# A change to a kernel

A Trainium2 kernel in raw Bass. Each change is traced through the code before it is run; then its result is given, and at the end why.

## The inputs

From the reference program:

~~~python
D_MODEL = 1024
BATCH = 1
SEQ = 128
DEPTH = 2
DEC_BATCH = 1
DEC_SEQ = 256
PAST_LEN = 128
GRID_W = 64
HEAD_DIM = 64
N_Q_HEADS = 8
N_KV_HEADS = 2
GROUP = N_Q_HEADS // N_KV_HEADS
ATT_W = N_Q_HEADS * HEAD_DIM
KV_W = N_KV_HEADS * HEAD_DIM
N_FREQ = HEAD_DIM // 4
ROPE_THETA = 10000.0
CONV_W = 512
POOL_W = 512
POOL_SIZES = (2, 4, 8, 16)
POOL_GROUPS = 4
POOL_GC = POOL_W // POOL_GROUPS
N_BRANCH = 4
BRANCH_W = 512
D_FF = -(-(8 * D_MODEL) // (3 * 256)) * 256
BLOCK = 128
WINDOW = 128
EPS = 1e-6
NEG = -1e30
kernel_name = "hybrid_diffusion_prefix_trunk_step"
_drawn_inputs = setup_inputs
def setup_inputs(seed: int = 0) -> dict:
    key = jax.random.key(seed)
    ks = jax.random.split(key, 32)
    n = lambda k, s, sc: jax.random.normal(k, s, jnp.float32) * sc
    n_in = 2 * ATT_W + 4 * KV_W + 3 * CONV_W + POOL_W + N_BRANCH * D_MODEL
    cshape = (DEC_BATCH, DEPTH, PAST_LEN, N_KV_HEADS, HEAD_DIM)
    return {
        'x_prompt': n(ks[0], (BATCH, SEQ, D_MODEL), 1.0),
        'x_sample': n(ks[1], (DEC_BATCH, DEC_SEQ, D_MODEL), 1.0),
        'cache_k_attn': n(ks[2], cshape, 1.0),
        'cache_v_attn': n(ks[3], cshape, 1.0),
        'cache_k_win': n(ks[4], cshape, 1.0),
        'cache_v_win': n(ks[5], cshape, 1.0),
        'c': n(ks[6], (DEC_BATCH, D_MODEL), 1.0),
        'c_ctx': n(ks[7], (D_MODEL,), 1.0),
        'w_mod': n(ks[8], (DEPTH, D_MODEL, 6 * D_MODEL), 0.5 * D_MODEL ** -0.5),
        'b_mod': n(ks[9], (DEPTH, 6 * D_MODEL), 0.01),
        'g_mix': 1.0 + n(ks[10], (DEPTH, D_MODEL), 0.02),
        'g_ffn': 1.0 + n(ks[11], (DEPTH, D_MODEL), 0.02),
        'w_in': n(ks[12], (DEPTH, D_MODEL, n_in), D_MODEL ** -0.5),
        'gq_attn': 1.0 + n(ks[13], (DEPTH, HEAD_DIM), 0.02),
        'gk_attn': 1.0 + n(ks[14], (DEPTH, HEAD_DIM), 0.02),
        'gq_win': 1.0 + n(ks[15], (DEPTH, HEAD_DIM), 0.02),
        'gk_win': 1.0 + n(ks[16], (DEPTH, HEAD_DIM), 0.02),
        'sink_win': n(ks[17], (DEPTH, N_Q_HEADS), 0.5),
        'conv_w': n(ks[18], (DEPTH, 3, CONV_W), 3 ** -0.5),
        'pool_w': n(ks[19], (DEPTH, POOL_GROUPS, POOL_GC, POOL_GC), POOL_GC ** -0.5),
        'pool_scale': 1.0 + n(ks[20], (DEPTH, POOL_W), 0.1),
        'w_branch': n(ks[21], (DEPTH, N_BRANCH, BRANCH_W, D_MODEL), BRANCH_W ** -0.5),
        'w_out': n(ks[22], (DEPTH, D_MODEL, D_MODEL), D_MODEL ** -0.5),
        'w_gate_up': n(ks[23], (DEPTH, D_MODEL, 2 * D_FF), D_MODEL ** -0.5),
        'w_down': n(ks[24], (DEPTH, D_FF, D_MODEL), D_FF ** -0.5),
    }
def setup_inputs(seed=0):
    import zlib
    import numpy as np
    out = dict(_drawn_inputs(seed))
    spreads = {}
    factors = {'cache_k_attn': 6.536,
     'cache_v_attn': 5.238,
     'cache_k_win': 5.266,
     'cache_v_win': 4.307,
     'b_mod': 3.164,
     'g_mix': 2.835,
     'g_ffn': 7.342,
     'gq_attn': 8.0,
     'gk_attn': 2.848,
     'gq_win': 8.0,
     'gk_win': 2.725,
     'sink_win': 8.0,
     'pool_scale': 2.87}
    for name, (base, spread) in spreads.items():
        noise = np.random.default_rng([zlib.crc32(name.encode()), seed]).standard_normal(out[name].shape)
        drawn = base * np.exp(spread * noise) if base else spread * noise
        out[name] = __import__('jax').numpy.asarray(drawn.astype(out[name].dtype))
    for name, factor in factors.items():
        out[name] = (out[name] * factor).astype(out[name].dtype)
    return out
~~~

## The kernel

This version passes the check below. Parts that the changes do not touch are left out, as marked.

~~~python
from contextlib import ExitStack
import numpy as np
import concourse.bass as bass
import concourse.mybir as mybir
P = 128
F32 = mybir.dt.float32
F32R = mybir.dt.float32r
ALU = mybir.AluOpType
ACT = mybir.ActivationFunctionType
AXX = mybir.AxisListType.X
DEPTH = 2
D = 1024
DC = D // P
T_LAT, T_CTX = 256, 128
T = T_LAT + T_CTX
TT = T // P
PAST = 128
HD = 64
NQ, NKV = 8, 2
# ... lines 20 to 26 left out
D_FF = -(-(8 * D) // (3 * 256)) * 256
FC = D_FF // P
EPS = 1e-6
NEG = -1e30
SCALE = HD ** -0.5
# ... lines 32 to 36 left out
LOOKAHEAD = 3
RING = 4
SLAB = 2048
LAT, CTX = slice(0, T_LAT), slice(T_LAT, T)
V_BMOD, V_GMIX, V_GFFN, V_CONV, V_PSC, V_GAIN = 0, 48, 56, 64, 76, 80
# ... lines 42 to 45 left out
K_HEAD, K_SEL, K_MEAN, K_EDGE = 1024, 1026, 1028, 1029
# ... lines 47 to 76 left out
def plan():
    units, slab_of = [], []
    def add(kind, indices, K, slab):
# ... lines 80 to 86 stand in the diff
        for s in range(2):
            add("norm", (2 + 4 * m + 2 * s, 3 + 4 * m + 2 * s), DC, ("pair", c0 + P * s))
    for s in range(2):
        for kind, c0 in (("u", C_U), ("gb", C_GB), ("gc", C_GC), ("pv", C_PV)):
            add(kind, (2 * s, 2 * s + 1), DC, ("in", c0 + 2 * P * s))
    for b, branch in enumerate((1, 3, 0, 2)):
# ... lines 93 to 99 stand in the diff
        add("a", (2 * s, 2 * s + 1), DC, ("gu", 2 * P * s))
        add("b", (2 * s, 2 * s + 1), DC, ("gu", D_FF + 2 * P * s))
    for s in range(4):
        k0 = 0
        for q, K in enumerate((6, 6, 5, 5)):
# ... lines 105 to 108 left out
    base = {}
    for n, u in enumerate(units):
        base.setdefault(u["kind"], n)
    U = len(units)
    hooks = [[] for _ in range(U)]
# ... lines 114 to 123 left out
    P0, G0 = base["u"], base["gate"]
# ... lines 125 to 144 left out
    done = k = 0
    for n in n_attn:
        done += units[n]["K"]
        while k < len(steps) and (k + 0.5) * weight / len(steps) <= done:
# ... lines 149 to 186 stand in the diff
N_F, N_D = BASE["a"], BASE["down"]
assert U % RING == 0 and S % RING == 0
class Signal:
    def __init__(self, sem, per_layer, before=0, step=1):
        self.sem, self.per_layer, self.before, self.step = sem, per_layer, before, step
    def __call__(self, l, k):
        return self.sem, (l * self.per_layer + (k + self.before + 1)) * self.step
class Steps:
    def __init__(self, sem, sizes, name):
        self.sem, self.sizes, self.name = sem, sizes, name
# ... lines 197 to 205 left out
        what, n, offset = self.marks.pop()
# ... lines 207 to 209 left out
def program(nc, io, sizes):
    with ExitStack() as ctx:
        base = (nc.sbuf_base + 63) // 64 * 64
        top = base
        def place(name, shape, dt=F32, at=None):
            nonlocal top
            size = 4 * int(np.prod(shape[1:]))
            size = (size + 31) // 32 * 32
            if at is None:
                at, top = top, top + size
            place.end = at + size
            return nc.alloc_sbuf_tensor_at(name, shape, dt, offset=at)
        raw = place("raw", [P, RING, SLAB])
# ... lines 223 to 227 left out
        G = top
# ... lines 229 to 232 left out
        Z = G + 2 * 16 * T * 4
# ... lines 234 to 257 left out
        nx = place("nx", [P, 4, T], at=Z)
        nf = place("nf", [P, 4, T], at=place.end)
# ... lines 260 to 285 stand in the diff
        exponent = place("exponent", [P, 1])
        assert top <= nc.sbuf_usable_end, (top, nc.sbuf_usable_end)
# ... lines 288 to 294 left out
        bank = psum("bank", [P, RING, 512])
        sc = psum("sc", [P, 2, 512])
        tr = psum("tr", [P, 2, 512])
# ... lines 298 to 303 stand in the diff
        q_stat = signal("q_stat", 10)
        q_bcast = signal("q_bcast", 10)
        v_turned = signal("v_turned", 2)
        k_turned = signal("k_turned", 2)
        past_turned = signal("past_turned", 2)
# ... lines 309 to 316 stand in the diff
        h_full = signal("h_full", 16)
        h_hi_ready = signal("h_hi_ready", 16)
# ... lines 319 to 321 left out
        past_ready = signal("past_ready", 2)
        exps = signal("exps", 24)
# ... lines 324 to 330 stand in the diff
        pool_hi = signal("pool_hi", 4)
        gate_ready = signal("gate_ready", 32)
# ... lines 333 to 337 left out
        lo_ready = signal("lo_ready", U, before=8)
# ... lines 339 to 345 left out
        v_ready = signal("v_ready", 2)
# ... lines 347 to 353 stand in the diff
        pool_ready = signal("pool_ready", 4)
        pool_split = signal("pool_split", 4)
        merge_done = signal("merge_done", 32)
# ... lines 357 to 359 left out
        ff_split = signal("ff_split", FC)
# ... lines 361 to 365 left out
        x_summed = signal("x_summed", 16, before=8)
# ... lines 367 to 369 left out
        vectors_in = signal("vectors_in", 0, step=16)
        tok_in = signal("tok_in", 0, step=16)
        past_in = signal("past_in", 1, step=16 * 2)
        vals_in = signal("vals_in", 1, step=16 * 2)
        pw_in = signal("pw_in", 1, step=16)
# ... lines 375 to 398 stand in the diff
            if u["shape"] == "pair":
# ... lines 400 to 418 stand in the diff
                def columns(w, c0, n=256, K=DC, r0=0):
                    to = dst[:, 0:K * n].rearrange("p (k c) -> p k c", k=K)
# ... lines 421 to 434 stand in the diff
                    to = dst.rearrange("p (k c) -> p k c", k=DC)
                    c = c0 if per else slice(c0, c0 + 256)
                    load(to[:, 0:4, :], w[:, 0:4, c])
                    load(to[:, 4:8, :], w[:, 4:8, c])
                elif what[0] == "pair":
                    w = io["w_in"][l].rearrange("(k p) c -> p k c", p=P)
                    to = dst.rearrange("p (k g c) -> p k g c", k=DC, g=2)
# ... lines 442 to 450 stand in the diff
                        load(to[:, 2:4, :], w[:, 2:4, c])
# ... lines 452 to 463 left out
                else:
                    _, s4, k0, K = what
                    columns(io["w_down"][l], 256 * s4, K=K, r0=k0)
# ... lines 467 to 472 stand in the diff
            stores = UNITS[N_P + 4]["slab"]
            with sp.Fori(0, DEPTH) as l:
                for s in range(0, a0):
                    if s == stores:
                        for m, name in enumerate(("attn", "win")):
                            sp.wait_ge(*k_out_ready(l, m))
                            sp.dma_start(io["k_" + name][0, l].rearrange("t h c -> t (h c)"), k_out[:, m, :]).then_inc(kv_stored.sem, 16)
# ... lines 480 to 499 left out
        def _(pe):
# ... lines 501 to 534 left out
            def three_units(l, n, chunk_ready):
                for m in range(n, n + 3):
                    pe.wait_ge(*lo_ready(l, m))
                for k in range(DC):
                    pe.wait_ge(*chunk_ready(k))
                    for m in range(n, n + 3):
                        ins = product(out_bank(m), parts(m, k), right_operand(m, k, 0), k == 0, k == DC - 1)
                        if k == DC - 1:
                            ins.then_inc(unit_done.sem, 1)
            def statistics(l, which):
                pe.wait_ge(*x_summed(l, -1 if which == 0 else 7))
                for t in range(TT):
                    ins = pe.matmul(tr[:, 0, t:t + 1], x_acc[:, P * t:P * t + P], const[:, K_MEAN:K_MEAN + 1],
                                    start=True, stop=True)
                ins.then_inc(x_stat.sem, 1)
            def broadcast(l, which):
                pe.wait_ge(*x_rs_ready(l, which))
                for t in range(TT):
# ... lines 553 to 596 stand in the diff
                    pe.matmul(tr[:, 1, 0:T_LAT], const[:, K_PERM:K_PERM + P], q_raw[:, i % 3, LAT], start=True, stop=True)
                    for t in range(TT):
                        ins = pe.matmul(tr[:, 1, T_LAT + 2 * t:T_LAT + 2 * t + 2], q_sq[:, i % 2, P * t:P * t + P],
                                        const[:, K_HEAD:K_HEAD + 2], start=True, stop=True)
                    ins.then_inc(q_stat.sem, 1)
                    reader[1] = q_mixed(l, i)
                elif what == "rnorm":
                    pe.wait_ge(*q_rs_ready(l, i))
                    claim(0)
                    for t in range(TT):
                        for g in range(2):
                            c = 2 * t + g
                            ins = pe.matmul(tr[64 * g:64 * g + 64, 0, P * t:P * t + P],
# ... lines 610 to 650 left out
                elif what == "attn":
# ... lines 652 to 658 left out
                    for b, v in enumerate(tiles):
                        for g in range(2):
                            ins = pe.matmul(tr[64 * g:64 * g + 64, 0, 384:512], vals[:, m, v, 64 * g:64 * g + 64],
                                            prob_t[:, i % 2, g, b, :], start=b == 0, stop=v == tiles[-1])
                    ins.then_inc(attn_out.sem, 1)
                elif what == "pool":
# ... lines 665 to 667 left out
                    for to, at in ((LAT, 16), (CTX, 32 + T_LAT)):
                        ins = pe.matmul(bank[:, n % RING, to], pw[:, i, :], pin[:, i % 2, at:at + to.stop - to.start],
# ... lines 670 to 677 stand in the diff
            pe.wait_ge(*tok_in(0, TT - 1))
            for k in range(DC):
                if k >= RING:
                    pe.wait_ge(*x_ready(0, k - RING - 8))
# ... lines 682 to 688 stand in the diff
                pe.transpose(tr[:, 0, P * l:P * l + NV], vec_raw[:, l, :], const[0:NV, K_ID:K_ID + NV]).then_inc(turned.sem, 1)
                pe.wait_ge(*evicted(0, 2 * l))
                pe.matmul(tr[:, 0, 256 + 4 * l:256 + 4 * l + 4], const[:, K_PERM:K_PERM + P],
# ... lines 692 to 707 stand in the diff
                for n in range(3, N_AC):
# ... lines 709 to 728 left out
                unit(l, N_F + 3)
# ... lines 730 to 739 stand in the diff
                if k >= RING:
                    pe.wait_ge(*evicted(0, 2 * DEPTH + (k - RING)))
                for c in range(4):
                    ins = pe.transpose(bank[:, k % RING, P * c:P * c + P],
                                       x[:, 4 * (k % 2) + c, P * (k // 2):P * (k // 2) + P], ident)
                ins.then_inc(turned.sem, 1)
        @block.scalar
        def _(act):
# ... lines 748 to 754 left out
            def post(l, n, it=0, per=0):
# ... lines 756 to 796 left out
                elif kind == "a":
                    act.activation(ff_t[:, i % 2, :], ps, ACT.Tanh, scale=0.5).then_inc(ff_tanh.sem, 1)
            def square(l, k):
                act.wait_ge(*x_ready(l, k))
# ... lines 801 to 812 stand in the diff
                elif what == "cache":
                    act.wait_ge(*past_turned(l, i))
                    act.copy(keys[:, i, 0:PAST], tr[:, 1, 0:P]).then_inc(past_ready.sem, 1)
                elif what == "scores":
                    act.wait_ge(*max_ready(l, i))
                    if i >= 2:
                        act.wait_ge(*probs_turned(l, i - 2))
                    nk = PAST + T_LAT if i % 3 < 2 else T_CTX
                    for g in range(2):
                        ins = act.activation(prob[:, i % 2, g, 0:nk], sc[:, g, 0:nk], ACT.Exp, scale=SCALE,
                                             bias=s_nm[i % 2][:, g:g + 1], accum_out=s_sum[i % 2][:, g:g + 1])
                    ins.then_inc(exps.sem, 1)
                    if i >= 12:
                        act.activation(s_se, s_sd, ACT.Exp).then_inc(sink_exp.sem, 1)
                elif what == "probsT":
                    act.wait_ge(*probs_turned(l, i))
                    if i >= 2:
                        act.wait_ge(*attn_out(l, i - 2))
                    nb = 3 if i % 3 < 2 else 1
                    act.copy(prob_t[:, i % 2, :, 0:nb, :], tr[:, :, 0:P * nb].rearrange("p g (b q) -> p g b q", b=nb))\
                        .then_inc(probs_t_ready.sem, 1)
                elif what == "attn":
                    m, c, t = i // 12, i % 12 // 3, i % 3
                    act.wait_ge(*attn_out(l, i))
                    act.copy(br_hi[:, 8 + 4 * m + c, P * t:P * t + P], tr[:, 0, 384:512]).then_inc(attn_hi.sem, 1)
                elif what == "conv":
                    act.wait_ge(*conv_ready(l, i))
                    act.copy(br_hi[:, i, LAT], cy[:, i % 2, 0:T_LAT])
                    act.copy(br_hi[:, i, CTX], cy[:, i % 2, T_LAT + 1:T + 1]).then_inc(conv_hi.sem, 1)
                elif what == "poolsplit":
                    act.wait_ge(*pooled(l, i))
                    n = BASE["pv"] + 8 * (i // 2) + i % 2
                    act.activation(br_hi[:, 4 + i, :], bank[:, n % RING, 0:T], ACT.Identity,
                                   scale=vec[:, V_PSC + i:V_PSC + i + 1]).then_inc(pool_hi.sem, 1)
            def norm(l, which):
# ... lines 848 to 852 left out
                for d in range(DC):
                    act.wait_ge(*x_normed(l, 8 * which + d))
                    if d >= 4:
                        act.wait_ge(*h_ready(l, 8 * which + d - 4))
                    for c, part in enumerate((LAT, CTX)):
                        ins = act.activation(nf[:, d % 4, part], nx[:, d % 4, part], ACT.Identity,
                                             scale=gain[:, which, d, c:c + 1], bias=modc[:, shift + d, c:c + 1])
                    ins.then_inc(h_full.sem, 1)
                    if d:
# ... lines 862 to 877 stand in the diff
            for k in range(DC):
                act.wait_ge(*x_ready(0, k - 8))
# ... lines 880 to 888 stand in the diff
                for n in range(0, N_AC):
                    slot(l, n)
                with act.Fori(0, 2) as it:
# ... lines 892 to 899 stand in the diff
                norm(l, 1)
# ... lines 901 to 908 left out
        def _(dve):
# ... lines 910 to 957 left out
            def after_split(l, n, it, per):
# ... lines 959 to 987 left out
                elif kind == "pv":
# ... lines 989 to 1005 left out
                    for at, m in ((16, T_LAT), (32 + T_LAT, T_CTX)):
                        ins = dve.scalar_tensor_tensor(p[:, at:at + m], src[:, at:at + m], 1.0 / w, p[:, at:at + m],
                                                       ALU.mult, ALU.subtract)
                    ins.then_inc(pool_ready.sem, 1)
                elif kind == "proj" and i >= 8:
                    d = i % 8
# ... lines 1012 to 1027 stand in the diff
                    own, other = vec[:, gi:gi + 1], vec[:, gi + 4:gi + 5]
                    dve.wait_ge(*q_stat(l, i))
                    if i >= 2:
                        dve.wait_ge(*q_rs_ready(l, i - 2))
                    dve.tensor_scalar(q_ms[i % 2], tr[:, 1, T_LAT:T_LAT + 6], EPS, None, ALU.add).then_inc(q_ms_ready.sem, 1)
# ... lines 1033 to 1096 left out
                elif what == "poolsplit":
                    n = BASE["pv"] + 8 * (i // 2) + i % 2
                    dve.wait_ge(*pool_hi(l, i))
                    lo_part(br_lo[:, 4 + i, :], bank[:, n % RING, 0:T], br_hi[:, 4 + i, :],
                            vec[:, V_PSC + i:V_PSC + i + 1]).then_inc(pool_split.sem, 1)
            def mean_square(l, which):
                dve.wait_ge(*x_stat(l, which))
# ... lines 1104 to 1110 stand in the diff
                def low(d):
                    dve.wait_ge(*h_hi_ready(l, 8 * which + d))
                    lo_part(h_lo[:, d, :], nf[:, d % 4, :], h_hi[:, d, :]).then_inc(h_ready.sem, 1)
                dve.wait_ge(*x_bcast(l, which))
                for d in range(DC):
                    if d >= 4:
                        dve.wait_ge(*h_full(l, 8 * which + d - 4))
                    dve.tensor_tensor(nx[:, d % 4, :], x[:, d, :], tr[:, 0, 0:T], ALU.mult).then_inc(x_normed.sem, 1)
                    if d >= 2:
                        low(d - 2)
# ... lines 1121 to 1132 stand in the diff
            dve.wait_ge(*cond_tanh(0, 1))
            s = chain.made(dve.scalar_tensor_tensor(cond_t[:, 0, :], cond_t[:, 0, :], 1.0, cond_t[:, 1, :], ALU.add, ALU.mult))
# ... lines 1135 to 1138 left out
            for k in range(DC):
                dve.wait_ge(*turned(0, 1 + k))
                dve.tensor_copy(x[:, k, :], bank[:, k % RING, 0:T]).then_inc(x_ready.sem, 1)
            for l in range(DEPTH):
                dve.wait_ge(*turned(0, 1 + DC + 2 * l))
                dve.tensor_copy(vec_all[:, l, 0:NV], tr[:, 0, P * l:P * l + NV]).then_inc(evicted.sem, 1)
# ... lines 1145 to 1151 stand in the diff
                dve.wait_ge(*vec_ready(l, 0))
                s = chain.made(dve.tensor_scalar(nsink[:, :], sink[:, bass.ds(l, 1), :].rearrange("p a v -> p (a v)"),
# ... lines 1154 to 1161 stand in the diff
                for n in range(0, N_AC):
                    slot(l, n)
# ... lines 1164 to 1190 left out
        def _(pool):
            chain = Steps(pool_step, sizes, "pool")
            def add_square(l, k):
# ... lines 1194 to 1196 left out
                if k % 8 == 1:
                    pool.tensor_tensor(x_acc[:, :], x_sq[:, 0, :], x_sq[:, 1, :], ALU.add).then_inc(x_summed.sem, 2)
                    return
                pool.wait_ge(*x_summed(l, k - 1))
                pool.tensor_tensor(x_acc[:, :], x_acc[:, :], x_sq[:, k % 2, :], ALU.add).then_inc(x_summed.sem, 1)
# ... lines 1202 to 1207 stand in the diff
            with pool.Fori(0, DEPTH) as l:
                rms(l, 0)
# ... lines 1210 to 1230 left out
SHAPES_OUT = {
# ... lines 1232 to 1237 left out
    io = {n: nc.dram_tensor(f"in_{n}", s, F32, kind="ExternalInput").ap() for n, s in shapes.items()}
# ... lines 1239 to 1254 left out
~~~

## The check

Each version is built for the chip and then run in the instruction-level simulator with its race detector on. The run must end, and the outputs must be finite and agree with the reference within bounds. A version can fail by a data race, a semaphore race, a deadlock, NaN or inf, wrong values, a read of memory that it has not written, or a refusal by the build. The simulator fills memory that was never written with NaN and refuses most reads of bytes that still belong to an earlier tile. The race detector takes semaphore waits and drains, with what follows from them, as order. Queue order serves between TensorE's matmuls and transposes, except in the row-tile case below; on another engine it does not order a compute instruction's write after an earlier compute instruction's read, whatever the distance. It also counts as data races, when nothing orders them, two engines on one PSUM bank and 32-partition quadrant, reads included; two matmuls from different row tiles of one tiling mode into one bank and quadrant; and two Pool instructions in which different Q7 cores both read or both write the same 16 partitions, the cores being counted from each operand's start partition. A wait on an engine's compute instruction covers its earlier compute instructions. Most reads of SBUF or PSUM bytes last written under another tensor's name are refused, padding included.

## Change 1, to the kernel above

~~~diff
--- before.py
+++ after.py
@@ -80,7 +80,7 @@
         slab_of.append(slab)
         for j, i in enumerate(indices):
             units.append(dict(kind=kind[j] if isinstance(kind, tuple) else kind, i=i, K=K,
-                              part=j, slab_no=len(slab_of) - 1, shape=slab[0]))
+                              part=j, slab=len(slab_of) - 1, shape=slab[0]))
     for m, c0 in enumerate((C_KVA, C_KVC)):
         add(("norm", "v"), (m, m), DC, ("in", c0))
     for m, c0 in enumerate((C_QA, C_QC)):
@@ -93,7 +93,8 @@
         for half in range(2):
             for s in (2 * half, 2 * half + 1):
                 add("gate", (8 * b + 2 * s, 8 * b + 2 * s + 1), DC, ("in", C_GL + branch * D + 2 * P * s))
-            add("proj", [8 * b + 4 * half + d for d in range(4)], 4, ("heads" if b > 1 else "branch", branch, half))
+            for d in (4 * half, 4 * half + 2):
+                add("proj", (8 * b + d, 8 * b + d + 1), 4, ("heads" if b > 1 else "branch", branch, P * d))
     for s in range(4):
         add("out", (2 * s, 2 * s + 1), DC, ("out", s))
     for s in range(FC // 2):
@@ -149,38 +150,21 @@
             hooks[n].extend(steps[k])
             k += 1
     assert k == len(steps)
-    p = 16
-    for n in range(P0, G0):
-        hooks[n].append(("mod", p))
-        hooks[n + 1].insert(0, ("sel", p))
-        p += 1
-    for b in range(4):
-        for x in (2, 4, 9, 12):
-            hooks[G0 + 16 * b + x].append(("mod", p))
-            hooks[G0 + 16 * b + x + 1].insert(0, ("sel", p))
-            p += 1
-    assert p == 48
-    slabs = [("mod", m) for m in range(8)]
-    where, taken = {}, 0
-    def upto(n):
-        nonlocal taken
-        while taken <= units[min(n, U - 1)]["slab_no"]:
-            where[taken] = len(slabs)
-            slabs.append(("w", taken))
-            taken += 1
-    for n in range(U):
-        upto(n + LOOKAHEAD)
-        for what, i in hooks[n]:
-            if what == "mod" and i % 2 == 0:
-                slabs.append(("mod", i // 2))
-    for u in units:
-        u["slab"] = where[u["slab_no"]]
+    AC = G0 + 32
+    for x, at in enumerate((3, 5, 8, 10, 12, 14)):
+        hooks[AC + at - 2].insert(0, ("load", x))
+        hooks[AC + at].append(("mod", x))
+        hooks[AC + at + 1].insert(0, ("sel", x))
+    F = base["a"] + 4
+    hooks[F] += [("load", 12), ("load_next", 0)]
+    hooks[F + 3] += [("mod", 12), ("mod_next", 0), ("load_next", 1)]
+    hooks[F + 5] += [("sel", 12), ("sel_next", 0), ("mod_next", 1)]
+    hooks[F + 7] += [("sel_next", 1)]
     last_unit = {}
     for n, u in enumerate(units):
-        last_unit[u["slab_no"]] = n
-    mod_slab = {i: s for s, (kind, i) in enumerate(slabs) if kind == "mod"}
-    return units, slab_of, slabs, hooks, base, last_unit, mod_slab
-UNITS, SLAB_OF, SLABS, HOOKS, BASE, LAST_UNIT, MOD_SLAB = plan()
+        last_unit[u["slab"]] = n
+    return units, slab_of, hooks, base, last_unit
+UNITS, SLABS, HOOKS, BASE, LAST_UNIT = plan()
 U, S = len(UNITS), len(SLABS)
 N_Q, N_P, N_G = 0, BASE["u"], BASE["gate"]
 N_AC, N_O = N_G + 32, BASE["out"]
@@ -260,26 +244,31 @@
         tok = place("tok", [P, TT, D], at=G)
         vec_raw = place("vec_raw", [NV, DEPTH, P], at=G + TT * D * 4)
         c_raw = place("c_raw", [2 * DC, P], at=place.end)
+        start_w = place("start_w", [P, 4, SLAB], at=place.end)
+        assert place.end <= Z
+        q_at = top
         q = place("q", [P, 8, T])
-        x_sq = place("x_sq", [P, 2, T], at=top - 8 * T * 4)
+        x_sq = place("x_sq", [P, 2, T], at=q_at)
         x_acc = place("x_acc", [P, T], at=place.end)
         keys = place("keys", [P, 2, PAST + T])
         vals = place("vals", [P, 2, 1 + TT, KVW])
         A0 = top
         prob = place("prob", [P, 2, 2, PAST + T_LAT])
         prob_t = place("prob_t", [P, 2, 2, 3, P])
-        ff_t = place("ff_t", [P, 2, T], at=A0)
+        mod_w = place("mod_w", [P, 2, SLAB], at=q_at + 3 * T * 4)
+        next_row = place("next_row", [P, 2, 2 * P], at=place.end)
+        ff_t = place("ff_t", [P, 2, T], at=place.end)
         ff_s = place("ff_s", [P, 2, T], at=place.end)
         ff_f = place("ff_f", [P, 2, T], at=place.end)
         assert place.end <= top
         const = place("const", [P, NK])
         cond = place("cond", [P, DC, 32])
-        cond_t = place("cond_t", [P, 2, 2 * DC], at=A0)
+        cond_t = place("cond_t", [P, 2, 2 * DC], at=A0 + 4096)
         vec_all = place("vec_all", [P, DEPTH, NVX])
         vec = place("vec", [P, NVX])
         modc = place("modc", [P, 48, 2])
         gain = place("gain", [P, 2, DC, 2])
-        mod_row = place("mod_row", [P, 2, P])
+        mod_row = place("mod_row", [P, 2, 2 * P])
         sink = place("sink", [P, DEPTH, NQ])
         nsink = place("nsink", [P, NQ])
         st = place("st", [P, 64])
@@ -298,6 +287,9 @@
         def signal(name, per_layer, before=0, step=1):
             return Signal(ctx.enter_context(nc.semaphore(name)), per_layer, before, step)
         slab_in = [signal(f"slab_in{s}", S // RING, step=32) for s in range(RING)]
+        start_in = [signal(f"start_in{s}", 0, step=32) for s in range(6)]
+        mod_in = [signal(f"mod_in{s}", (10, 6)[s], step=32) for s in range(2)]
+        next_in = signal("next_in", 8, step=32)
         unit_done = signal("unit_done", U, before=RING)
         x_stat = signal("x_stat", 2)
         x_bcast = signal("x_bcast", 2)
@@ -309,8 +301,10 @@
         scores = signal("scores", 24)
         probs_turned = signal("probs_turned", 24)
         attn_out = signal("attn_out", 24)
-        mod_sum = signal("mod_sum", 48)
-        mod_col = signal("mod_col", 48)
+        mod_sum = signal("mod_sum", 16)
+        mod_col = signal("mod_col", 16)
+        next_sum = signal("next_sum", 8, before=8)
+        next_col = signal("next_col", 8, before=8)
         pooled = signal("pooled", 4)
         turned = signal("turned", 0)
         hi_ready = signal("hi_ready", U)
@@ -324,7 +318,8 @@
         sink_exp = signal("sink_exp", 12)
         probs_t_ready = signal("probs_t_ready", 24)
         attn_hi = signal("attn_hi", 24)
-        mod_row_ready = signal("mod_row_ready", 48)
+        mod_row_ready = signal("mod_row_ready", 16)
+        next_row_ready = signal("next_row_ready", 8, before=8)
         conv_in = signal("conv_in", 8)
         pool_in = signal("pool_in", 4)
         conv_hi = signal("conv_hi", 4)
@@ -347,7 +342,8 @@
         max_ready = signal("max_ready", 24)
         probs_ready = signal("probs_ready", 24)
         attn_ready = signal("attn_ready", 24)
-        mod_ready = signal("mod_ready", 48)
+        mod_ready = signal("mod_ready", 16)
+        next_ready = signal("next_ready", 8, before=8)
         gain_ready = signal("gain_ready", 2)
         conv_ready = signal("conv_ready", 4)
         conv_split = signal("conv_split", 4)
@@ -375,24 +371,45 @@
         kv_stored = signal("kv_stored", 1, step=16 * 4)
         y_stored = signal("y_stored", 0, step=16)
         block = ctx.enter_context(nc.Block())
-        def load_vector(act, k):
-            l, k = divmod(k, 10)
-            to = vec_raw[:, l, :]
+        def load_vector(engine, k):
             rows = [
                 (V_BMOD, 48, io["b_mod"]), (V_GMIX, 8, io["g_mix"]), (V_GFFN, 8, io["g_ffn"]),
                 (V_CONV, 12, io["conv_w"]), (V_PSC, 4, io["pool_scale"]),
             ]
             if k < 5:
                 r, n, src = rows[k]
-                src = src[l].rearrange("a (k p) -> (a k) p", p=P) if k == 3 else src[l].rearrange("(k p) -> k p", p=P)
-                act.dma_start(to[r:r + n, :], src).then_inc(vectors_in.sem, 16)
+                src = src.rearrange("l a (k p) -> (a k) l p", p=P) if k == 3 else src.rearrange("l (k p) -> k l p", p=P)
+                engine.dma_start(vec_raw[r:r + n, :, :], src).then_inc(vectors_in.sem, 16)
             elif k < 9:
                 g = k - 5
-                src = io[("gq_attn", "gk_attn", "gq_win", "gk_win")[g]][l:l + 1, :]
-                act.dma_start(to[V_GAIN + g:V_GAIN + g + 1, :].rearrange("a (r c) -> a r c", r=2),
-                              src.unsqueeze(1).broadcast_to([1, 2, HD])).then_inc(vectors_in.sem, 16)
+                src = io[("gq_attn", "gk_attn", "gq_win", "gk_win")[g]].unsqueeze(1).unsqueeze(0)
+                engine.dma_start(vec_raw[V_GAIN + g:V_GAIN + g + 1, :, :].rearrange("a l (r c) -> a l r c", r=2),
+                                 src.broadcast_to([1, DEPTH, 2, HD])).then_inc(vectors_in.sem, 16)
             else:
-                act.dma_start(sink[:, l, :], io["sink_win"][l:l + 1, :].broadcast_to([P, NQ])).then_inc(vectors_in.sem, 16)
+                src = io["sink_win"].rearrange("l h -> (l h)").unsqueeze(0)
+                engine.dma_start(sink[:, :, :].rearrange("p l h -> p (l h)"), src.broadcast_to([P, DEPTH * NQ]))\
+                    .then_inc(vectors_in.sem, 16)
+        next_bank = [sc[:, 1, :], tr[:, 1, :]]
+        start_bank = [sc[:, 0, :], sc[:, 1, :], tr[:, 0, :], tr[:, 1, :]]
+        def mod_index(i, it):
+            return i + it * 6 if i < 12 else 12 + it
+        def mod_load_index(i, it):
+            return i // 2 + it * 3 if i < 12 else 6 + it
+        def run_hooks(engine, l, n, it, hook, takes):
+            hooks = HOOKS[n]
+            for what, i in hooks:
+                if not what.endswith("_next"):
+                    hook(l, what, i, it)
+            following = [h for h in hooks if h[0] in takes]
+            if following:
+                with engine.If(l < DEPTH - 1):
+                    for what, i in following:
+                        hook(l, what, i, it)
+        def load_mod(engine, w, l, columns, done):
+            src = io["w_mod"][l].rearrange("(k p) c -> p k c", p=P)
+            to = w.rearrange("p (k c) -> p k c", k=DC)
+            for k in (slice(4, 8), slice(0, 4)):
+                engine.dma_start(to[:, k, :], src[:, k, columns]).then_inc(done, 16)
         def weights_of(n, to):
             u = UNITS[n]
             K, j, slot = u["K"], u["part"], u["slab"] % RING
@@ -400,19 +417,13 @@
                 dst = to[:, n % RING, :].rearrange("p (k g c) -> p k g c", k=DC, g=2)
                 return dst, raw[:, slot, :].rearrange("p (k g i c) -> p k g i c", k=DC, g=2, i=2)[:, :, :, j, :]
             dst = to[:, n % RING, 0:K * P].rearrange("p (k c) -> p k c", k=K)
-            cols = 512 if u["kind"] == "proj" else 256
-            return dst, raw[:, slot, 0:K * cols].rearrange("p (k c) -> p k c", k=K)[:, :, P * j:P * j + P]
+            return dst, raw[:, slot, 0:K * 2 * P].rearrange("p (k c) -> p k c", k=K)[:, :, P * j:P * j + P]
         @block.sync
         def _(sp):
             def slab(l, s, it=0, per=0):
-                slot, kind, i = s % RING, *SLABS[s]
-                before = s - RING
-                bkind, bi = SLABS[before % S]
-                if bkind == "mod":
-                    sp.wait_ge(*mod_sum(l, 2 * bi + 1 + it * (per // 2)))
-                else:
-                    wrap = U if before < 0 else 0
-                    sp.wait_ge(*lo_ready(l, LAST_UNIT[bi] - wrap + it * (2 * per)))
+                slot = s % RING
+                before, wrap = (s - RING) % S, U if s < RING else 0
+                sp.wait_ge(*lo_ready(l, LAST_UNIT[before] - wrap + it * (2 * per)))
                 dst, done = raw[:, slot, :], slab_in[slot].sem
                 def load(to, rows):
                     sp.dma_start(to, rows).then_inc(done, 16)
@@ -421,14 +432,7 @@
                     a = w.rearrange("(k p) c -> p k c", p=P)[:, r0:r0 + K, c0 if isinstance(c0, slice) else slice(c0, c0 + n)]
                     load(to[:, 0:K // 2, :], a[:, 0:K // 2, :])
                     load(to[:, K // 2:K, :], a[:, K // 2:K, :])
-                if kind == "mod":
-                    w = io["w_mod"][l].rearrange("(k p) c -> p k c", p=P)
-                    to = dst.rearrange("p (k c) -> p k c", k=DC)
-                    c = bass.ds(256 * i + it * 512, 256) if per else slice(256 * i, 256 * i + 256)
-                    load(to[:, 0:4, :], w[:, 0:4, c])
-                    load(to[:, 4:8, :], w[:, 4:8, c])
-                    return
-                what = SLAB_OF[i]
+                what = SLABS[s]
                 if what[0] == "in":
                     c0 = bass.ds(what[1] + it * (2 * D), 256) if per else what[1]
                     w = io["w_in"][l].rearrange("(k p) c -> p k c", p=P)
@@ -442,9 +446,9 @@
                     for g in (1, 0):
                         load(to[:, :, g, :], w[:, :, what[1] + 256 * g:what[1] + 256 * g + P])
                 elif what[0] in ("branch", "heads"):
-                    _, branch, hf = what
-                    to = dst.rearrange("p (k c) -> p k c", k=4)
-                    c = slice(512 * hf, 512 * hf + 512)
+                    _, branch, c0 = what
+                    to = dst[:, 0:4 * 256].rearrange("p (k c) -> p k c", k=4)
+                    c = slice(c0, c0 + 256)
                     if what[0] == "branch":
                         w = io["w_branch"][l, branch].rearrange("(k p) c -> p k c", p=P)
                         load(to[:, 0:2, :], w[:, 0:2, c])
@@ -467,6 +471,11 @@
             sp.dma_start(const[:, :], io["const"]).then_inc(loaded.sem, 16)
             sp.dma_start(c_raw[0:DC, :], io["c"].rearrange("a (k p) -> (a k) p", p=P)).then_inc(loaded.sem, 16)
             sp.dma_start(c_raw[DC:2 * DC, :], io["c_ctx"].rearrange("(k p) -> k p", p=P)).then_inc(loaded.sem, 16)
+            for g in range(8):
+                if g >= 6:
+                    sp.wait_ge(*next_sum(0, g - 6 - 8))
+                w = start_w[:, g % 6, :] if g % 6 < 4 else mod_w[:, g % 6 - 4, :]
+                load_mod(sp, w, 0, slice(256 * g, 256 * g + 256), start_in[g % 6].sem)
             a0, a1 = UNITS[N_AC]["slab"], UNITS[N_O]["slab"]
             f1, d0 = UNITS[N_F + 4]["slab"], UNITS[N_D]["slab"]
             assert (a1 - a0) == 16 and (d0 - f1) == 20
@@ -553,44 +562,40 @@
                     ins = pe.matmul(tr[:, 0, P * t:P * t + P], x_rs[:, t:t + 1].broadcast_to([P, P]), ident,
                                     start=True, stop=True)
                 ins.then_inc(x_bcast.sem, 1)
-            def mod_place(p):
-                return sc[:, p % 2, :] if p < 16 else tr[:, 1, 384:512]
-            def mod(l, p, it=0):
-                m = p // 2
-                s = MOD_SLAB[m]
-                if p % 2 == 0:
-                    pe.wait_ge(*slab_in[s % RING](l, s // RING + it * 2))
-                if p >= 40:
-                    pe.wait_ge(*mod_ready(l, p - 1 + it * 4))
-                elif p >= 16:
-                    claim(1)
-                    reader[1] = mod_row_ready(l, p)
-                elif p >= 2:
-                    pe.wait_ge(*mod_ready(l, p - 2))
-                w = raw[:, s % RING, :].rearrange("p (k c) -> p k c", k=DC)
-                out = mod_place(p)
+            def mod_matmul(out, w, done):
+                w = w.rearrange("p (k c) -> p k c", k=DC)
                 for k in range(DC):
                     j = k % 4
-                    ins = pe.matmul(out[32 * j:32 * j + 32, 0:P], cond[:, k, :], w[:, k, P * (p % 2):P * (p % 2) + P],
-                                    start=k < 4, stop=k >= 4)
-                ins.then_inc(mod_sum.sem, 1)
-            def sel(l, p, it=0):
-                pe.wait_ge(*mod_row_ready(l, p + it * 4))
-                out = mod_place(p)
-                if 16 <= p < 40:
-                    claim(1)
-                    reader[1] = mod_ready(l, p)
-                pe.matmul(out[:, 0:2], mod_row[:, p % 2, :], const[:, K_SEL:K_SEL + 2], start=True,
-                          stop=True).then_inc(mod_col.sem, 1)
+                    ins = pe.matmul(out[32 * j:32 * j + 32, 0:2 * P], cond[:, k, :], w[:, k, :], start=k < 4, stop=k >= 4)
+                ins.then_inc(done, 1)
+            def mod_select(out, row, done):
+                for y in range(2):
+                    ins = pe.matmul(out[:, 2 * y:2 * y + 2], row[:, P * y:P * y + P], const[:, K_SEL:K_SEL + 2],
+                                    start=True, stop=True)
+                ins.then_inc(done, 1)
             reader = {}
             def claim(b):
                 if reader.get(b):
                     pe.wait_ge(*reader[b])
             def hook(l, what, i, it):
                 if what == "mod":
-                    mod(l, i, it)
+                    f, slot = mod_index(i, it), i % 2
+                    pe.wait_ge(*mod_in[slot](l, mod_load_index(i, it)))
+                    if i >= 12:
+                        pe.wait_ge(*mod_ready(l, f - 1))
+                    elif i >= 2:
+                        pe.wait_ge(*mod_ready(l, f - 2))
+                    mod_matmul(sc[:, slot, :], mod_w[:, slot, :], mod_sum.sem)
                 elif what == "sel":
-                    sel(l, i, it)
+                    pe.wait_ge(*mod_row_ready(l, mod_index(i, it)))
+                    mod_select(sc[:, i % 2, :], mod_row[:, i % 2, :], mod_col.sem)
+                elif what == "mod_next":
+                    pe.wait_ge(*next_in(l, i + 2 * it))
+                    pe.wait_ge(*next_ready(l, i + 2 * it - 2))
+                    mod_matmul(next_bank[i], mod_w[:, 1, :], next_sum.sem)
+                elif what == "sel_next":
+                    pe.wait_ge(*next_row_ready(l, i + 2 * it))
+                    mod_select(next_bank[i], next_row[:, i, :], next_col.sem)
                 elif what == "stat":
                     pe.wait_ge(*q_copied(l, i))
                     claim(1)
@@ -670,8 +675,7 @@
                                         start=True, stop=True)
                     ins.then_inc(pooled.sem, 1)
             def after(l, n, it=0):
-                for what, i in HOOKS[n]:
-                    hook(l, what, i, it)
+                run_hooks(pe, l, n, it, hook, ("mod_next", "sel_next"))
             pe.nop().then_inc(unit_done.sem, RING)
             pe.wait_ge(*loaded(0, 2))
             pe.transpose(tr[:, 1, 0:2 * DC], c_raw[:, :], const[0:2 * DC, K_ID:K_ID + 2 * DC]).then_inc(turned.sem, 1)
@@ -682,7 +686,7 @@
                 for t in range(TT):
                     ins = pe.transpose(bank[:, k % RING, P * t:P * t + P], tok[:, t, P * k:P * k + P], ident)
                 ins.then_inc(turned.sem, 1)
-            pe.wait_ge(*vectors_in(0, 10 * DEPTH - 1))
+            pe.wait_ge(*vectors_in(0, 9))
             for l in range(DEPTH):
                 if l:
                     pe.wait_ge(*evicted(0, 2 * l - 1))
@@ -692,16 +696,20 @@
                           vec_all[:, l, V_GAIN:V_GAIN + 4], start=True, stop=True).then_inc(turned.sem, 1)
             pe.wait_ge(*evicted(0, 2 * DEPTH - 1))
             pe.wait_ge(*cond_ready(0, 1))
+            for g in range(10):
+                if g < 8:
+                    pe.wait_ge(*start_in[g % 6](0, g // 6))
+                    if g >= 4:
+                        pe.wait_ge(*next_ready(0, g - 4 - 8))
+                    w = start_w[:, g % 6, :] if g % 6 < 4 else mod_w[:, g % 6 - 4, :]
+                    mod_matmul(start_bank[g % 4], w, next_sum.sem)
+                if g >= 2:
+                    pe.wait_ge(*next_row_ready(0, g - 2 - 8))
+                    mod_select(start_bank[(g - 2) % 4], next_row[:, g % 2, :], next_col.sem)
             with pe.Fori(0, DEPTH) as l:
                 reader.clear()
                 statistics(l, 0)
-                for p in range(16):
-                    mod(l, p)
-                    if p:
-                        sel(l, p - 1)
-                    if p == 3:
-                        broadcast(l, 0)
-                sel(l, 15)
+                broadcast(l, 0)
                 three_units(l, N_Q, lambda k: h_ready(l, k))
                 for n in range(0, 3):
                     after(l, n)
@@ -730,10 +738,12 @@
                 with pe.Fori(0, 4) as it:
                     for n in range(N_F + 4, N_F + 12):
                         unit(l, n, it, 8)
+                        after(l, n, it)
                 for n in range(N_F + 36, N_D):
                     unit(l, n)
-                pe.wait_ge(*ff_split(l, FC - 1))
                 for n in range(N_D, U):
+                    if n < N_D + 8 and n % 2 == 0:
+                        pe.wait_ge(*ff_split(l, UNITS[n]["k0"] + UNITS[n]["K"] - 1))
                     unit(l, n)
             pe.wait_ge(*x_ready(DEPTH - 1, 15))
             for k in range(2 * TT):
@@ -801,12 +811,31 @@
                 act.wait_ge(*x_summed(l, k - 2))
                 act.activation(x_sq[:, k % 2, :], x[:, k % 8, :], ACT.Square).then_inc(x_squared.sem, 1)
             def hook(l, what, i, it):
-                if what == "mod":
-                    act.wait_ge(*mod_sum(l, i + it * 4))
+                if what == "load":
+                    f, slot = mod_index(i, it), i % 2
+                    if i < 2:
+                        act.wait_ge(*attn_ready(l, 23))
                     if i >= 2:
-                        act.wait_ge(*mod_col(l, i - 2 + it * 4))
-                    src = sc[:, i % 2, 0:P] if i < 16 else tr[:, 1, 384:512]
-                    act.copy(mod_row[:, i % 2, :], src).then_inc(mod_row_ready.sem, 1)
+                        act.wait_ge(*mod_sum(l, f - (2 if i < 12 else 1)))
+                    columns = bass.ds(256 * (8 + i) + it * (6 * 256), 256) if i < 12 else bass.ds(256 * 20 + it * 256, 256)
+                    load_mod(act, mod_w[:, slot, :], l, columns, mod_in[slot].sem)
+                elif what == "mod":
+                    f = mod_index(i, it)
+                    act.wait_ge(*mod_sum(l, f))
+                    if i >= 2:
+                        act.wait_ge(*mod_col(l, f - (2 if i < 12 else 1)))
+                    act.copy(mod_row[:, i % 2, :], sc[:, i % 2, 0:2 * P]).then_inc(mod_row_ready.sem, 1)
+                elif what == "load_next":
+                    k = i + 2 * it
+                    if i:
+                        act.wait_ge(*next_sum(l, k - 1))
+                    else:
+                        act.wait_ge(*mod_sum(l, 11))
+                    load_mod(act, mod_w[:, 1, :], (l + 1) % DEPTH, bass.ds(256 * i + it * 512, 256), next_in.sem)
+                elif what == "mod_next":
+                    act.wait_ge(*next_sum(l, i + 2 * it))
+                    act.wait_ge(*next_col(l, i + 2 * it - 2))
+                    act.copy(next_row[:, i, :], next_bank[i][:, 0:2 * P]).then_inc(next_row_ready.sem, 1)
                 elif what == "kout":
                     act.wait_ge(*k_turned(l, i))
                     act.copy(k_out[:, i, :], tr[:, 1, 0:P]).then_inc(k_out_ready.sem, 1)
@@ -862,16 +891,13 @@
                         round_chunk(d - 1)
                 round_chunk(DC - 1)
             def slot(l, n, it=0, per=0, spi=0, ahead=True):
+                run_hooks(act, l, n, it, hook, ("load_next", "mod_next"))
                 if ahead:
                     split(l, n + LOOKAHEAD, it, per, spi)
                 post(l, n, it, per)
-                for what, i in HOOKS[n]:
-                    hook(l, what, i, it)
             for t in range(TT):
                 rows = io["x_sample"][0, P * t:P * t + P, :] if t < 2 else io["x_prompt"][0]
                 act.dma_start(tok[:, t, :], rows).then_inc(tok_in.sem, 16)
-            for k in range(10 * DEPTH):
-                load_vector(act, k)
             act.wait_ge(*turned(0, 0))
             act.activation(cond_t[:, 0, :], tr[:, 1, 0:2 * DC], ACT.Tanh, scale=0.5).then_inc(cond_tanh.sem, 1)
             act.copy(cond_t[:, 1, :], tr[:, 1, 0:2 * DC]).then_inc(cond_tanh.sem, 1)
@@ -880,9 +906,12 @@
                 if k >= 2:
                     act.wait_ge(*x_summed(0, k - 2 - 8))
                 act.activation(x_sq[:, k % 2, :], x[:, k, :], ACT.Square).then_inc(x_squared.sem, 1)
+            for g in range(8):
+                act.wait_ge(*next_sum(0, g - 8))
+                if g >= 2:
+                    act.wait_ge(*next_col(0, g - 2 - 8))
+                act.copy(next_row[:, g % 2, :], start_bank[g % 4][:, 0:2 * P]).then_inc(next_row_ready.sem, 1)
             with act.Fori(0, DEPTH) as l:
-                for p in range(16):
-                    hook(l, "mod", p, 0)
                 for n in range(LOOKAHEAD):
                     split(l, n)
                 norm(l, 0)
@@ -892,8 +921,7 @@
                     for n in range(N_AC, N_AC + 16):
                         slot(l, n, it, 16, 8)
                 for d in range(DC):
-                    if d == 0:
-                        act.wait_ge(*merge_done(l, 31))
+                    act.wait_ge(*merge_done(l, 24 + d))
                     act.mul(br_hi[:, d, :], merged[:, d, :], 0.5).then_inc(merged_hi.sem, 1)
                 for n in range(N_O, N_F):
                     slot(l, n)
@@ -1012,16 +1040,19 @@
                     dve.wait_ge(*made["t"])
                     m = merged[:, d, :]
                     dve.tensor_tensor(m, m, gate_t[:, d % 4, :], ALU.add).then_inc(merge_done.sem, 1)
+            def mod_columns(c, src, b, done):
+                dve.tensor_tensor(modc[:, c, :], src.rearrange("p (y c) -> p y c", c=2),
+                                  b.unsqueeze(2).broadcast_to([P, 2, 2]), ALU.add).then_inc(done, 1)
             def hook(l, what, i, it):
                 if what == "sel":
-                    dve.wait_ge(*mod_col(l, i + it * 4))
-                    src = sc[:, i % 2, 0:2] if i < 16 else tr[:, 1, 384:386]
-                    if i >= 40:
-                        to = modc[:, bass.ds(i + it * 4, 1), :].rearrange("p a c -> p (a c)")
-                        b = vec[:, bass.ds(V_BMOD + i + it * 4, 1)]
-                    else:
-                        to, b = modc[:, i, :], vec[:, V_BMOD + i:V_BMOD + i + 1]
-                    dve.tensor_tensor(to, src, b.broadcast_to([P, 2]), ALU.add).then_inc(mod_ready.sem, 1)
+                    dve.wait_ge(*mod_col(l, mod_index(i, it)))
+                    c = 16 + 2 * i + it * 12 if i < 12 else 40 + it * 2
+                    mod_columns(bass.ds(c, 2), sc[:, i % 2, 0:4], vec[:, bass.ds(c, 2)], mod_ready.sem)
+                elif what == "sel_next":
+                    dve.wait_ge(*next_col(l, i + 2 * it))
+                    c = bass.ds(2 * i + it * 4, 2)
+                    b = vec_all[:, bass.ds((l + 1) % DEPTH, 1), c].rearrange("p a v -> p (a v)")
+                    mod_columns(c, next_bank[i][:, 0:4], b, next_ready.sem)
                 elif what == "stat":
                     g = i if i < 2 else (i - 2) // 4
                     gi = V_GAIN + (2 * g + 1 if i < 2 else 2 * g)
@@ -1104,7 +1135,7 @@
                 dve.tensor_scalar(x_ms, tr[:, 0, 0:TT], EPS, None, ALU.add).then_inc(x_ms_ready.sem, 1)
             def norm(l, which):
                 sc_, g_ = (M_SC1, M_SC2)[which], (V_GMIX, V_GFFN)[which]
-                dve.wait_ge(*mod_ready(l, sc_ + 7))
+                dve.wait_ge(*(next_ready(l, -1) if which == 0 else mod_ready(l, 11)))
                 dve.scalar_tensor_tensor(gain[:, which, :, :], modc[:, sc_:sc_ + 8, :], 1.0,
                                          vec[:, g_:g_ + 8].unsqueeze(2).broadcast_to([P, DC, 2]), ALU.add, ALU.mult)\
                     .then_inc(gain_ready.sem, 1)
@@ -1121,12 +1152,11 @@
                 low(DC - 2)
                 low(DC - 1)
             def slot(l, n, it=0, per=0, ahead=True):
+                run_hooks(dve, l, n, it, hook, ("sel_next",))
                 before_split(l, n, it, per)
                 if ahead:
                     split(l, n + LOOKAHEAD, it, per)
                 after_split(l, n, it, per)
-                for what, i in HOOKS[n]:
-                    hook(l, what, i, it)
             made, ff_made = {}, {}
             dve.nop().then_inc(lo_ready.sem, 8)
             s = chain.made(dve.memset(cond[:, :, :], 0.0))
@@ -1145,7 +1175,10 @@
                 dve.wait_ge(*turned(0, 2 + DC + 2 * l))
                 dve.tensor_copy(vec_all[:, l, NV:NVX], tr[:, 0, 256 + 4 * l:256 + 4 * l + 4]).then_inc(evicted.sem, 1)
             dve.wait_ge(*evicted(0, 2 * DEPTH - 1))
-            dve.wait_ge(*vectors_in(0, 10 * DEPTH - 1))
+            dve.wait_ge(*vectors_in(0, 9))
+            for g in range(8):
+                dve.wait_ge(*next_col(0, g - 8))
+                mod_columns(slice(2 * g, 2 * g + 2), start_bank[g % 4][:, 0:4], vec_all[:, 0, 2 * g:2 * g + 2], next_ready.sem)
             with dve.Fori(0, DEPTH) as l:
                 chain.enter("layer", l)
                 dve.tensor_copy(vec[:, :], vec_all[:, bass.ds(l, 1), :].rearrange("p a v -> p (a v)")).then_inc(vec_ready.sem, 1)
@@ -1154,8 +1187,6 @@
                                                  -1.0, None, ALU.mult))
                 dve.wait_ge(*s)
                 mean_square(l, 0)
-                for p in range(16):
-                    hook(l, "sel", p, 0)
                 for n in range(LOOKAHEAD):
                     split(l, n)
                 norm(l, 0)
@@ -1202,6 +1233,8 @@
             def rms(l, which):
                 pool.wait_ge(*x_ms_ready(l, which))
                 pool.tensor_tensor(x_rs, x_ms, exponent[:, 0:1].broadcast_to([P, TT]), ALU.pow).then_inc(x_rs_ready.sem, 1)
+            for k in range(10):
+                load_vector(pool, k)
             pool.wait_ge(*chain.made(pool.memset(exponent[:, :], -0.5)))
             for k in range(DC):
                 add_square(0, k - 8)
~~~

### Trace

1. The hunks, in order.
- `plan`: key `slab_no` becomes `slab`; proj slabs hold two units; hooks `load/mod/sel` at `AC+at`, `*_next` hooks at `F = base["a"]+4`; `SLABS` is now `slab_of`.
- Placement: new `start_w` in the G region; `mod_w` at `q_at+3*T*4`; `next_row`, `ff_t/s/f` follow it; `cond_t` at `A0+4096`; `mod_row` doubled.
- Signals: new `start_in`, `mod_in`, `next_in`, `next_sum/col/row_ready/ready`; mod signals 48 to 16.
- `load_vector`: 10 DMAs, both layers each; `next_bank`, `start_bank`, `run_hooks` with `If`, `load_mod`.
- `weights_of`, `slab`: 256 columns per slab, mod branch removed.
- SP: prologue of 8 `load_mod`.
- PE: `mod_matmul`, `mod_select`, hooks, prologue, `after` in the FFN loop, finer `ff_split` waits.
- ACT: load and copy hooks, hooks moved to the front of `slot`, prologue copies, `merge_done(l, 24+d)`.
- DVE: `mod_columns`, norm wait, hooks first, prologue.
- Pool: issues `load_vector`.

2. Counts. Slabs: 2+4+8, then 4×2×4 = 32, 4 out, 22 a/b (FC = 22), 16 down: S = 88. Units: 4+8+16+64+8+44+32 = 176. Both divide by 4. `a1-a0` = 32 units = 16 slabs; `d0-f1` = 40 units = 20 slabs. Both asserts hold. `mod_in[0]`: i = 0,2,4 in two trips plus i = 12 in four trips = 10; `mod_in[1]` = 6, as declared. `mod_sum`: 12+4 = 16. `mod_load_index(12,it)` = 6..9 continues 0..5. `vectors_in(0,9)` = 160 = 10×16.

3. Addresses from `q_at`, in bytes. q 0..12288; x_sq 0..3072; x_acc 3072..4608; keys 2×512×4 = 4096 to 16384; vals 2×4×128×4 = 4096 (KVW taken as 128) to A0 = 20480; prob 6144 to 26624; prob_t 6144 to top 32768. mod_w 4608..20992 covers q, keys, vals and the first 512 bytes of prob. next_row 20992..23040; ff_t, ff_s, ff_f end at 32256 ≤ 32768. cond_t at 24576..24704 lies clear of mod_w and next_row. start_w ends at G+12288+1024+512+32768 = G+46592 ≤ Z = G+49152. Growth of `top` is 1 KiB; the total cannot be formed.

4. Prologue, g = 0..9. SP g = 0..3 fill start_w, g = 4,5 fill mod_w. g = 6 waits `next_sum(0,-8)` = 1, the matmul of g = 0 that read start_w[0]; `start_in[0](0,1)` = 64 counts both loads. PE g = 4 waits `next_ready(0,-8)` = 1, DVE's read of bank 0. ACT g = 2 waits `next_col(0,-8)` = 1, the select that read next_row[0]. The select overwrites a bank only after `next_row_ready`, and DVE reads only after `next_col`, so the three engines take each bank in turn. tr[:,0] and tr[:,1] are first taken after `evicted(0,3)` and `cond_ready`. PE's `statistics(0,0)` writes tr[:,0], last used by g = 6: is DVE's read of g = 6 ordered before it? `statistics` waits only `x_summed(l,-1)`, which comes from Pool and ACT squares issued before ACT's prologue copies. PE's select for g = 7 waited `next_row_ready(0,-1)`; ACT's copy 7 waited `next_col(0,-3)`, a PE signal. PE's last wait on DVE is at g = 7: `next_ready(0,-5)` = 4, that is g = 3.

5. Following step 4. PE order at the end: g = 8 select into `start_bank[2]` = tr[:,0], columns 0:4, `next_col` = 7; g = 9 select into tr[:,1]; then `pe.matmul(tr[:, 0, t:t + 1], x_acc...)` in `statistics`. DVE, for g = 6: `dve.wait_ge(*next_col(0, g - 8))` = 7, then `mod_columns` reads `start_bank[2][:, 0:4]` = tr[:,0,0:4], all 128 partitions. The statistics matmuls write tr[:,0,0:3]. Between the select and those matmuls PE waits on `next_row_ready(0,-1)` = 8 and `x_summed(0,-1)` = 8. Neither follows from DVE's g = 6: ACT's copies wait `next_sum` and `next_col` only; `next_sum` 8 follows `next_ready` 4; `x_summed` 8 follows `x_squared` and `x_ready`, raised by DVE before its prologue loop. `reader.clear()` adds no wait and `statistics` calls no `claim`. So a TensorE write and a VectorE read of the same bytes in one bank have no order. The Trainium skill, "PSUM — Partial Sum Buffer", states that two engines on one bank and quadrant collide and that the guard must be a semaphore. The old code put these chunks in `sc` only, so tr[:,0] had no such reader. This is a data race on the first layer, on every schedule as far as ordering goes.

6. Earlier than that? SP's prologue DMAs write start_w and mod_w. start_w lies after c_raw, apart from tok and vec_raw, and nothing has used it. mod_w is read by PE at g = 4,5 after `start_in[4]`, `start_in[5]`, under its own name. `cond` is written before `cond_ready`. Rows of `mod_matmul` cover partitions 0..127, columns 0:256, which is what ACT copies; all four are column tiles with K = 128, so no row-tile conflict. The Pool DMAs cast nothing. No earlier fault appears in the printed lines.

7. SP's first `slab` loads go to `raw`, with `lo_ready(0, LAST_UNIT[84]-U)` = index 169−176 = −7, value 2, met by the preset 8. Later reuse of the G region and of q, keys, vals after the prologue is partly in left-out lines; it is not judged.

8. Build points. `UNITS[n]["k0"]` needs a `k0` key; lines 105 to 108 are left out, so it cannot be confirmed. `engine.If(l < DEPTH - 1)` and `io["w_mod"][(l+1) % DEPTH]` take loop expressions; the Trainium skill does not say whether they are accepted. `mod_columns` has one PSUM input and writes SBUF, which is legal on VectorE.

9. Gate loop. ACT loads i = 0 and i = 1 wait `attn_ready(l,23)` before overwriting q, keys, vals and prob; load i ≥ 2 waits `mod_sum(l,f-2)`. On trip it = 1, i = 0 (f = 6) waits only the long-met `attn_ready`; slot 0 was last read by f = 4, and ACT's mod hook for i = 5 waited `mod_sum(l,5)` before, which covers it. PE mod i = 0, it = 1 writes sc[:,0] without `mod_ready(l,4)`; i = 5 waited only `mod_ready(l,3)`. Order may come through unit waits on `lo_ready`, since DVE runs hooks before its split: sel 4 at slot AC+13 precedes the split for unit AC+16, and PE's mod at AC+19 follows that unit. That closes it.

10. FFN loop. `mod_next` k = 0 waits `next_ready(l,-2)` = 7 for l = 0; `next_in` values 32..256 each wait for a load issued after `next_sum(k-1)` for odd k; for even k from 2 on ACT's earlier `mod_next` waited `next_sum(k-1)`, and for k = 0 the load waits `mod_sum(l,11)`. With l = 1 the next hooks are skipped and `next_ready(1,-1)` = 16 = 8+8 is met. At layer 1 `next_bank` uses tr[:,1], so `statistics` on tr[:,0] has no such conflict there.

11. Weighing. Counts, asserts and placements agree, and no printed line deadlocks. The first fault that the printed lines show is step 5: the statistics matmul into tr[:,0,0:3] against DVE's read of tr[:,0,0:4] for g = 6, with no wait between them. A build refusal over `k0` or `If` would come earlier but rests on unseen lines. The forecast is a data race on PSUM at the start of layer 0.

Verdict before the run: it fails with a data race (chance of passing: 7 in 100).

### Result

The version failed with a data race.

~~~text
PsumBankConflict: PSUM bank conflict (core 0): PE WRITE(tr) and the earlier DVE READ(tr) both use PSUM bank 6, partitions 0-31, and nothing orders them: the earlier instruction is DVE instruction #23 and engine PE is only synchronized with DVE instructions through #20.
Prior Instruction I-7590 : DVE TensorTensor wait:S[next_col]>=7 out=[dt.float32@modc_99_set+24:[[96, 128], [1, 4]]] in=[dt.float32@tr_set:[[1024, 128], [1, 4]], dt.float32@vec_all_97_set+12:[[176, 128], [1, 2], [0, 2]]] op=AluOpType.add  update:S[next_ready]++1
Current Instruction I-1219 :  PE Matmult wait:S[x_summed]>=R[PE_tmp_1216] out=[dt.float32@tr_set:[[1024, 128], [1, 1]]] in=[dt.float32@const_94_set+1028:[[1157, 128], [1, 1]], dt.float32@x_acc_84_set:[[384, 128], [1, 128]]] start_tensor_calc=True stop_tensor_calc=True tile_size=(128, 128) tile_position=(0, 0) 
~~~

## Trying a fix

Step 5 found this: DVE instruction #23, waiting `next_col` 7, is its g = 6 read; the PE matmul waiting `x_summed` belongs to `statistics`. PE is synchronized only through DVE #20. PE needs a wait on DVE's last prologue read, before the layer loop, which also covers g = 7.

~~~diff
--- before.py
+++ after.py
@@ -707,4 +707,5 @@
                     pe.wait_ge(*next_row_ready(0, g - 2 - 8))
                     mod_select(start_bank[(g - 2) % 4], next_row[:, g % 2, :], next_col.sem)
+            pe.wait_ge(*next_ready(0, -1))
             with pe.Fori(0, DEPTH) as l:
                 reader.clear()
~~~

`next_ready(0, -1)` is 8, reached when DVE finishes g = 7, so both `tr` banks and `sc` are free before layer 0. PE has already issued both last selects, and ACT's copies need only those PE signals, so no cycle arises. No count or space changes. The remaining risk is a later fault in the moved hooks or the `mod_w` overlay, whose partners are partly left out; a pass is more likely. Chance of passing: 77 in 100.

The patched version passed the check.

The run confirms that the new wait closes the race and that the build and the simulator accept the rest; the patched version was not run on a chip. This is a cure by real order. Count 7 would order the reported read; 8 also takes in g = 7. With 8, PE also gives up overlapping `statistics` with the g = 7 read, which is of `tr[:, 1, :]`, a bank that `statistics` does not write. The forecast's "ACT's copies need only those PE signals" is false: the last copy waits `next_sum` 8 and `next_col` 6, not the last two selects.

## Why change 1 failed

The rule comes from the message and agrees with the Trainium skill, "PSUM — Partial Sum Buffer": two engines on one bank and quadrant need a semaphore between them.

Before the change, the DVE reads of `tr[:, 0, :]` in the prologue ended with the `vec_all` copies, and `pe.wait_ge(*evicted(0, 2 * DEPTH - 1))` covered the last of them. That line still stands, but it now comes before the new reads.

A chip would be exposed too (not run): `modc` chunks 12 and 13 could be wrong, and the skill page reports `PSUM_COLLISION` for overlapping accesses.

The trace in hindsight. Step 5 decided it, on step 4's count of PE's waits on DVE; both hold.

The build accepted `k0`, `If` and the `(l + 1) % DEPTH` index, which settles step 8. The reuse left open in step 7 is untouched by the repair, and the patched version passes the check. The trace named no second fault.

Resting on left-out lines, among others: step 2 (down slabs and units), step 3 (KVW taken as 128) and step 9 (unit waits on `lo_ready`).

To carry over. When a new prologue rotates work through PSUM banks and its reuse waits lag by the ring depth, the last trips' reads are covered by no wait inside the loop, unless another wait there covers them (as `next_row_ready` does for ACT's reads here). For each bank, find the first access by another engine after the loop and check that a wait before it, direct or through what the wait follows, covers the last access inside the loop.
